# A change to a kernel

A Trainium2 kernel in raw Bass. Each change is traced through the code before it is run; then its result is given, and at the end why.

## The inputs

From the reference program:

~~~python
D_MODEL = 2048
BATCH = 1
SEQ = 512
DEPTH = 1
DEC_BATCH = 1
DEC_SEQ = 256
PAST_LEN = 128
ATTN_HEADS = 16
ATTN_HEAD_DIM = 128
ATTN_WIDTH = ATTN_HEADS * ATTN_HEAD_DIM
DILATED_PATTERNS = ((128, 1), (512, 4), (2048, 16))
N_BUCKETS = 32
BUCKET_MAX_DIST = 1024
SSM_HEADS = 32
SSM_HEAD_DIM = 64
SSM_WIDTH = SSM_HEADS * SSM_HEAD_DIM
SSM_GROUPS = 4
SSM_HEADS_PER_GROUP = SSM_HEADS // SSM_GROUPS
SSM_STATE = 128
CONV_WIDTH = 5
CHUNK = 128
CONV_CH = SSM_WIDTH + 2 * SSM_GROUPS * SSM_STATE
MIX_WIDTH = ATTN_WIDTH + SSM_WIDTH
IN_COLS = 4 * ATTN_WIDTH + SSM_WIDTH + CONV_CH + 2 * SSM_HEADS
EPS = 1e-6
kernel_name = "hybrid_dilated_attn_ssd_encoder"
_drawn_inputs = setup_inputs
def setup_inputs(seed: int = 0) -> dict:
    key = jax.random.key(seed)
    ks = jax.random.split(key, 16)
    f32 = jnp.float32
    dt0 = jnp.exp(jax.random.uniform(ks[8], (DEPTH, SSM_HEADS), f32) * (math.log(0.1) - math.log(0.001))
                  + math.log(0.001))
    dt1 = jnp.exp(jax.random.uniform(ks[9], (DEPTH, SSM_HEADS), f32) * (math.log(0.1) - math.log(0.001))
                  + math.log(0.001))
    return {
        "x_prompt": jax.random.normal(ks[0], (BATCH, SEQ, D_MODEL), f32),
        "x_sample": jax.random.normal(ks[1], (DEC_BATCH, DEC_SEQ, D_MODEL), f32),
        "pre_norm_g": 1.0 + 0.1 * jax.random.normal(ks[2], (DEPTH, D_MODEL), f32),
        "w_in": jax.random.normal(ks[3], (DEPTH, D_MODEL, IN_COLS), f32) * D_MODEL ** -0.5,
        "rel_bias_table": 0.5 * jax.random.normal(ks[4], (N_BUCKETS, ATTN_HEADS), f32),
        "attn_norm_g": 1.0 + 0.1 * jax.random.normal(ks[5], (DEPTH, ATTN_WIDTH), f32),
        "conv_w": jax.random.normal(ks[6], (DEPTH, CONV_WIDTH, CONV_CH), f32) * CONV_WIDTH ** -0.5,
        "conv_b": 0.02 * jax.random.normal(ks[7], (DEPTH, CONV_CH), f32),
        "dt_bias_fwd": dt0 + jnp.log(-jnp.expm1(-dt0)),
        "dt_bias_bwd": dt1 + jnp.log(-jnp.expm1(-dt1)),
        "a_log_fwd": jnp.log(jax.random.uniform(ks[10], (DEPTH, SSM_HEADS), f32, 1.0, 16.0)),
        "a_log_bwd": jnp.log(jax.random.uniform(ks[11], (DEPTH, SSM_HEADS), f32, 1.0, 16.0)),
        "d_skip": 1.0 + 0.1 * jax.random.normal(ks[12], (DEPTH, SSM_HEADS), f32),
        "ssm_norm_g": 1.0 + 0.1 * jax.random.normal(ks[13], (DEPTH, SSM_WIDTH), f32),
        "w_out": jax.random.normal(ks[14], (DEPTH, MIX_WIDTH, D_MODEL), f32) * MIX_WIDTH ** -0.5,
        "post_norm_g": 1.0 + 0.1 * jax.random.normal(ks[15], (DEPTH, D_MODEL), f32),
    }
def setup_inputs(seed=0):
    import zlib
    import numpy as np
    out = dict(_drawn_inputs(seed))
    spreads = {}
    factors = {'conv_b': 2.956}
    for name, (base, spread) in spreads.items():
        noise = np.random.default_rng([zlib.crc32(name.encode()), seed]).standard_normal(out[name].shape)
        drawn = base * np.exp(spread * noise) if base else spread * noise
        out[name] = __import__('jax').numpy.asarray(drawn.astype(out[name].dtype))
    for name, factor in factors.items():
        out[name] = (out[name] * factor).astype(out[name].dtype)
    return out
~~~

## The kernel

This version passes the check below. Parts that the changes do not touch are left out, as marked.

~~~python
import math
from contextlib import ExitStack
import numpy as np
import concourse.bass as bass
from concourse import mybir
P = 128
D_MODEL = 2048
SEQ, DEC_SEQ = 512, 256
T = SEQ + DEC_SEQ
HEADS, HEAD_DIM = 16, 128
WINDOWS = ((128, 1), (512, 4), (2048, 16))
N_BUCKETS, BUCKET_MAX_DIST = 32, 1024
# ... lines 13 to 27 left out
Q_MADE = [_i for _i in range(HEADS) if _i == 0 or _i % 4]
STREAM = [("k", 0)]
for _i in range(1, HEADS):
    STREAM += [("k", _i)] if _i in Q_MADE else [("q", _i), ("k", _i)]
STREAM += [("za", HEADS - 1), ("zs", HEADS - 1)]
# ... lines 33 to 38 left out
assert STREAM_CHUNKS == NCH + IT_CHUNKS * HEADS
# ... lines 40 to 49 left out
NP = Z_P + HEADS - 1
# ... lines 51 to 84 left out
NBW = D_MODEL // NB
# ... lines 86 to 125 left out
def encoder(nc, x_prompt, x_sample, pre_g, w_in, rel_table, attn_g, conv_w, conv_b, dtb_f, dtb_b,
# ... lines 127 to 132 left out
    with ctx:
# ... lines 134 to 286 left out
        strip_out = sem("strip_out")
# ... lines 288 to 362 left out
        LAST = HEADS - 1
# ... lines 364 to 376 left out
        def _(pool):
# ... lines 378 to 397 left out
                if n:
                    pool.wait_ge(sum_e_out, 16 * n)
                load(second[1], BLOCK_GROUPS[step][1], k, c, sum_e_in)
            def add(buf, other):
                nc.gpsimd.tensor_tensor(buf, buf, other, ALU.add).then_inc(sum_done, 1)
            def store(buf, n, q, gone):
                step, k, c = turns[n]
                pool.wait_ge(sum_done, 4 * n + q + 1)
                row = ((step * 4 + (0, 2, 1, 3)[q]) * GRP + k) * P
                pool.dma_start(t_scr[row:row + P, c:c + SUM_COLS], buf).then_inc(gone, 16)
            pool.wait_ge(cb_stored, 16 * SSM_GROUPS)
            pool.wait_ge(half_done, HP)
            load_first(0)
            load_third(0)
            load_first(1)
            for n in range(SUM_TURNS):
                (a, b), (d, e) = first[n % 2], second
                pool.wait_ge(sum_a_in[n % 2], 32 * (n // 2) + 32)
                add(a, b)
                store(a, n, 0, sum_a_out[n % 2])
                load_fourth(n)
                pool.wait_ge(sum_d_in, 16 * n + 16)
                add(b, d)
                add(d, a)
                store(b, n, 1, sum_a_out[n % 2])
                store(d, n, 2, sum_d_out)
                pool.wait_ge(sum_e_in, 16 * n + 16)
                add(e, d)
                store(e, n, 3, sum_e_out)
                if n + 2 < SUM_TURNS:
                    load_first(n + 2)
                if n + 1 < SUM_TURNS:
                    load_third(n + 1)
            for i in range(2):
                pool.wait_ge(sum_a_out[i], 16 * SUM_TURNS)
            pool.wait_ge(sum_d_out, 16 * SUM_TURNS)
            pool.wait_ge(sum_e_out, 16 * SUM_TURNS)
            nc.gpsimd.memset(tap_a[:, 0:2], 0.0).then_inc(sum_done, 1)
            nc.gpsimd.memset(tap_b[:, P + 2:P + 6], 0.0).then_inc(sum_done, 1)
            nc.gpsimd.memset(tap_b[:, P + 6 + DEC_SEQ:], 0.0).then_inc(sum_done, 1)
            pool.wait_ge(sum_done, 4 * SUM_TURNS + 3)
            pool.wait_ge(c1_out, 16 * QQ_P)
            pool.wait_ge(c2_out, 16 * QQ_P)
            for h in range(HEADS):
                rows = zx_scr[(ZX_XS + h) * P:(ZX_XS + h + 1) * P, :]
                if h > 0:
                    pool.wait_ge(xc_out, XC_OUT + 48 * h)
                pool.dma_start(tap_a[:, 2:HALF_T + 4], rows[:, 0:HALF_T + 2]).then_inc(xc_in, 16)
                pool.dma_start(tap_b[:, 0:P + 2], rows[:, HALF_T - 2:SEQ]).then_inc(xc_in, 16)
                pool.dma_start(tap_b[:, P + 6:P + 6 + DEC_SEQ], rows[:, SEQ:T]).then_inc(xc_in, 16)
                pool.wait_ge(xc_silu, XC_SILU + h + 1)
                pool.dma_start(rows[:, 0:HALF_T], tap_a[:, 2:HALF_T + 2]).then_inc(xc_out, 16)
                pool.dma_start(rows[:, HALF_T:SEQ], tap_b[:, 2:P + 2]).then_inc(xc_out, 16)
                pool.dma_start(rows[:, SEQ:T], tap_b[:, P + 6:P + 6 + DEC_SEQ]).then_inc(xc_out, 16)
            def store_att(a):
                pool.wait_ge(att_gated, a + 1)
                pool.dma_start(u_scr[a * P:(a + 1) * P, :], za).then_inc(ua_stored, 16)
            def store_y(a):
                pool.wait_ge(y_gated, a + 1)
                pool.dma_start(u_scr[(a + HEADS) * P:(a + HEADS + 1) * P, :], x_of(a)).then_inc(ys_stored, 16)
            def load_er(a):
                if a > 0:
                    pool.wait_ge(off_read, 2 * a)
                for h in range(2):
                    pool.dma_start(er[64 * h:64 * h + 64, :].rearrange("p (d n) -> p d n", d=2)[:, :, P:T],
                                   er_scr.rearrange("(d h) t -> d (h t)", d=2)[:, (2 * a + h) * T + P:(2 * a + h + 1) * T]
                                   .partition_broadcast(64)).then_inc(er_in, 16)
            def load_cb_across(g):
                if g > 0:
                    pool.wait_ge(off_read, 8 * g)
                pool.dma_start(cb[:, 0:PAIRS * P], cb_scr[g * P:(g + 1) * P, 0:PAIRS * P]).then_inc(cb_in, 16)
            def load_cb_within(g):
                if g > 0:
                    pool.wait_ge(wmat_done, 4 * g)
                pool.dma_start(cb[:, PAIRS * P:], cb_scr[g * P:(g + 1) * P, PAIRS * P:]).then_inc(cb_own_in, 16)
            def load_q(i):
                if i > 0:
                    pool.wait_ge(sscores_ready, i)
                pool.dma_start(raw_qk[:, T:2 * T], zx_scr[(ZX_Q + i) * P:(ZX_Q + i + 1) * P, :]).then_inc(q0_in, 16)
            pool.wait_ge(pads, 3)
# ... lines 478 to 488 stand in the diff
                load_er(a)
# ... lines 490 to 497 stand in the diff
        def _(sp):
            def load_x(t):
                src = x_prompt[0, t * P:(t + 1) * P, :] if t < PCH else x_sample[0, (t - PCH) * P:(t - PCH + 1) * P, :]
                sp.dma_start(x_rows[t], src).then_inc(x_in[t], 16)
            def load_dt(c):
                src = w_rows[:, c * KC:(c + 1) * KC, COL_DT:COL_DT + 64]
                sp.dma_start(w_raw[:, c, :].rearrange("p (k n) -> p k n", k=KC)[:, :, 0:64], src).then_inc(w_in_s[c], 16)
            load_x(0)
            sp.dma_start(ident, squares[:, 0:P]).then_inc(small_in, 16)
            sp.dma_start(par_a, conv_w[0].rearrange("k (t p) -> (k t) p", p=P)).then_inc(small_in, 16)
            r = 0
            for v in (conv_b, pre_g, attn_g, ssm_g):
                n = v.shape[1] // P
                sp.dma_start(par_b[r:r + n, :], v[0].rearrange("(t p) -> t p", p=P)).then_inc(small_in, 16)
                r += n
            for t in range(1, 4):
                load_x(t)
            for c in range(NCH):
                load_dt(c)
            load_x(4)
            load_x(5)
            def load_w(n, col, c, rows=None):
                k0 = (c if rows is None else rows) * KC
                src = w_rows[:, k0:k0 + KC, ds(col, P)]
                sp.wait_ge(w_lo_done, n - NCH + 1)
                sp.dma_start(w_raw[:, c, :].rearrange("p (k n) -> p k n", k=KC), src).then_inc(w_in_s[c], 16)
            sp.dma_start(sq_c[:, P:], squares[:, P:]).then_inc(hot_in, 16)
            sp.dma_start(table[0:32, :], rel_table).then_inc(hot_in, 16)
            sp.dma_start(hot, hots).then_inc(hot_in, 16)
            for c in range(NCH):
                load_w(NCH + c, COL_B, c)
            for c in range(2):
                load_w(2 * NCH + c, COL_C, c)
            sp.wait_ge(brow_read, 2)
            sp.dma_start(brow_scr, brow).then_inc(brow_out, 16)
            sp.wait_ge(xt_done, 2 * KT)
            for q, v in enumerate((dtb_f, dtb_b)):
                sp.dma_start(dtb_row[:, 32 * q:32 * q + 32], v.partition_broadcast(P).rearrange("p a b -> p (a b)")
                             ).then_inc(row_in, 16)
            for q, v in enumerate((alog_f, alog_b)):
                sp.dma_start(a_row[:, 32 * q:32 * q + 32], v.partition_broadcast(P).rearrange("p a b -> p (a b)")
                             ).then_inc(row_in, 16)
            sp.dma_start(skip_row, d_skip.partition_broadcast(P).rearrange("p a b -> p (a b)")).then_inc(row_in, 16)
            for c in range(2, NCH):
                load_w(2 * NCH + c, COL_C, c)
            with sp.Fori(1, SSM_GROUPS) as g:
                gcol = sp.snap(g * P)
                for j, base in enumerate((COL_B, COL_C)):
                    for c in range(NCH):
                        load_w(NCH + 2 * NCH * g + NCH * j + c, gcol + base, c)
            for m in range(WIN * NCH):
                j, c = divmod(m, NCH)
                load_w(win_chunk(m), COL_V + j * P, c)
            def load_raw(q, p, kind, after=None, count=None):
                kh, n = divmod(q, 2)
                dst = (raw_a, raw_b, raw_c, raw_d)[q]
                pitch, cols, _ = PAIR_KINDS[kind]
                src = w_rows[:, kh * HK:(kh + 1) * HK, ds(p * pitch + cols[n], P)]
                if after is not None:
                    sp.wait_ge(after, count)
                sp.dma_start(dst.rearrange("p (k n) -> p k n", k=HK), src).then_inc(raw_in[q], 16)
            def store_c1(p, kind):
                pitch, _, rows = PAIR_KINDS[kind]
                dst = zx_scr[ds(p * pitch + rows[0], P), :]
                sp.wait_ge(comb_done, 3 * p + 3)
                sp.dma_start(dst, c1_buf).then_inc(c1_out, 16)
            def store_c2(p, kind):
                pitch, _, rows = PAIR_KINDS[kind]
                dst = zx_scr[ds(p * pitch + rows[1], P), :]
                sp.wait_ge(c21_done, p + 1)
                sp.dma_start(dst, c2_buf).then_inc(c2_out, 16)
            def pair_transfers(p, before, this, after):
                if before is not None:
                    store_c2(p - 1, before)
                load_raw(0, p + 1, after, wsum_done, 4 * p + 4)
                load_raw(1, p + 1, after, w_lo_done, half_of(p, 10))
                load_raw(2, p + 1, after, w_lo_done, half_of(p, 12))
                load_raw(3, p + 1, after, w_lo_done, half_of(p, 14))
                store_c1(p, this)
            sp.wait_ge(rows_stored, 48)
# ... lines 578 to 608 left out
            sp.wait_ge(xc_out, XC_OUT + 48 * HEADS)
# ... lines 610 to 621 left out
            sp.wait_ge(sscores_ready, HEADS)
            sp.dma_start(raw_qk[:, :].rearrange("p (k t) -> p k t", k=GRP),
                         u_scr[g0 * P:(g0 + GRP) * P, :].rearrange("(k p) t -> p k t", p=P)).then_inc(u_first_in, 16)
            sp.wait_ge(vt_ready, 2 * HEADS)
            sp.wait_ge(pv_ready, 2 * HEADS)
# ... lines 627 to 662 left out
            sp.wait_ge(ua_stored, 16 * HEADS)
# ... lines 664 to 704 left out
        def _(pe):
# ... lines 706 to 752 left out
            def gemm_half(n, tile, parity, half, between=None):
                if half == 0 and (not isinstance(tile, int) or tile >= 2):
                    pe.wait_ge(tile_out, tile - 1)
                for c in (2 * half, 2 * half + 1):
# ... lines 757 to 769 left out
                    if last is not None:
                        last.then_inc(w_used, 1)
                    if between is not None and c % 2 == 0:
# ... lines 773 to 805 left out
            def bc_tiles(g, post):
                for half in range(4):
                    gemm_half(NCH + 2 * NCH * g + NCH * (half // 2), 1 + 2 * g + half // 2, 1 - half // 2, half % 2)
                    if post is None and half == 1:
                        dt_transposes()
                    if post is None and half == 3:
                        dt_cumulate()
                    if post is not None and half == 2:
                        cb_prompt(post)
                    if post is not None and half == 3:
# ... lines 816 to 946 left out
            def across_chunks(a):
# ... lines 948 to 950 left out
                if a < LAST:
# ... lines 952 to 1038 left out
            def head(a):
# ... lines 1040 to 1053 left out
                if a < LAST:
# ... lines 1055 to 1057 left out
            for a in range(HEADS):
                head(a)
            def part(par, slot, bank, t, at=0, n=NBW):
# ... lines 1061 to 1067 left out
            def sums_of_squares(j):
                if j == STAT_FIRST:
                    pe.wait_ge(ssum_ready, 1)
                elif j == STAT_ATT:
                    pe.wait_ge(att_gated, HEADS)
# ... lines 1073 to 1088 left out
            def first_step():
                sums_of_squares(STAT_ATT)
                for nb in range(1, NB):
                    pe.wait_ge(w2_lo_done, nb)
                    for t in range(TT):
                        pe.wait_ge(acc_added, (nb - 1) * TT + (t + 1))
                        part(0, nb % 2, t, t)
# ... lines 1096 to 1144 left out
            def last_step():
                for n, (nb, t, _, c0, cols) in enumerate(LAST_ORDER):
# ... lines 1147 to 1153 left out
                    part(0, w2_slot(UNITS - NB + nb), n % TT, t, c0 - nb * NBW, cols)
            for k in range(GRP):
                pe.wait_ge(m_lo_done, k + 1)
                pe.wait_ge(w2_piece_lo, k + 1)
                for t in ((2, 3, 0, 1) if k == 0 else range(4)):
                    if k == 0 and t % 2 == 0:
                        pe.wait_ge(tile_out, tile_of(("zs", "za")[t // 2], LAST) + 1)
# ... lines 1161 to 1167 left out
            within_chunks(LAST)
            pe.wait_ge(off_read, 2 * HEADS)
            part(0, 0, 4, 4)
            pe.wait_ge(diag_read, HEADS)
            sums_of_squares(STAT_FIRST)
            part(0, 0, 5, 5)
# ... lines 1174 to 1177 left out
        def _(act):
# ... lines 1179 to 1242 left out
                    silu(bcT[q], bc_conv[q], bc_silu)
                    act.wait_ge(bc_silu, 2 * post + q + 1)
                    nc.scalar.activation(bcT_hi[q][:, :], bcT[q], ACT.Copy).then_inc(bc_hi_done, 1)
            def bc_steps(g, post):
                for s in range(4):
                    for m in (2 * s + 4, 2 * s + 5):
                        split_hi(NCH + 2 * NCH * g + m, m % NCH, 1 + 2 * g + m // NCH)
                    if s == 1:
                        tile_ready(1 + 2 * g)
                        if post is not None:
                            act.wait_ge(bc_conved, 2 * post + 1)
                        else:
                            act.wait_ge(pads, 2)
                        tile_padded(1, bc_raw[0])
                        if post is not None:
                            silu_of_bc(post)
                        else:
                            act.wait_ge(row_in, 80)
                            nc.scalar.activation(a_row, a_row, ACT.Exp).then_inc(a_exp, 1)
                            act.wait_ge(dt_exp_arg, 1)
                            nc.scalar.activation(du, du, ACT.Exp).then_inc(dt_exp, 1)
                    if s == 3:
                        tile_ready(2 + 2 * g)
                        if post is not None:
                            act.wait_ge(bc_conved, 2 * post + 2)
                        tile_padded(0, bc_raw[1])
                        if post is not None:
                            store_cb(post)
                            act.wait_ge(cb_stored, 16 * post + 16)
                        else:
                            rows_and_coefs()
            def rows_and_coefs():
                act.wait_ge(adt_ready, 1)
                nc.scalar.activation(log_dt, dt_nat, ACT.Ln).then_inc(dt_log, 1)
                act.wait_ge(cum_ready, 2)
                nc.scalar.activation(loc_rows[:, 0:SEQ], ps[0:64, 5, :], ACT.Copy).then_inc(rows_read, 1)
                nc.scalar.activation(loc_rows[:, SEQ:T], ps[0:64, 6, 0:DEC_SEQ], ACT.Copy).then_inc(rows_read, 1)
                act.wait_ge(rows_read, 2)
                nc.scalar.activation(er_rows, loc_rows, ACT.Exp).then_inc(rows_read, 1)
                act.dma_start(loc_scr, loc_rows).then_inc(rows_stored, 16)
                act.wait_ge(rows_read, 3)
                act.dma_start(er_scr[0:32, P:T], er_rows[32:64, 0:T - P]).then_inc(rows_stored, 16)
                act.dma_start(er_scr[32:64, P:T], er_rows[0:32, P:T]).then_inc(rows_stored, 16)
                act.wait_ge(cum_ready, 3)
                nc.scalar.activation(coef4, ps[:, 7, 0:PAIRS * 32].rearrange("p (r q h) -> p r q h", q=16, h=2), ACT.Exp
                                     ).then_inc(coef_exp, 1)
            for s in range(2):
                for m in (2 * s + 4, 2 * s + 5):
                    split_hi(m, m % NCH, m // NCH)
                if s == 1:
                    tile_ready(0)
                    for b in range(2):
                        out = nc.scalar.activation(dtT[:, b * HALF_T:(b + 1) * HALF_T], ps[0:64, b, 0:HALF_T], ACT.Copy)
                        if b:
                            out.then_inc(dt_out, 1)
                    act.wait_ge(dt_out, 1)
                    nc.scalar.activation(cur[0:1, 120:121], cur[0:1, 114:115], ACT.Copy).then_inc(tile_out, 1)
            def make_strips(h, part):
                n = P // 4
                act.dma_start(strip_scr[h * P:(h + 2) * P, :].rearrange("(h p) t -> h p t", h=2)[:, part * n:(part + 1) * n, :],
                              bass.AP(brow_scr.tensor, h * BROW + P - 1 - part * n, [[BROW, 2], [-1, n], [1, STRIP]])
                              ).then_inc(strip_out, 16)
            act.wait_ge(brow_out, 16)
            for part in range(4):
                make_strips(0, part)
            bc_steps(0, None)
            with act.Fori(0, SSM_GROUPS - 1) as g:
                bc_steps(g + 1, g)
            last = SSM_GROUPS - 1
            def silu_of_gates(a):
                for dst, came in ((za, za_in), (zs, zs_in)):
                    act.wait_ge(came, 16 * a + 16)
                    nc.scalar.activation(dst, dst, ACT.Silu).then_inc(z_silu, 1)
            def exp_of_decays(a):
                act.wait_ge(decay_arg, a + 1)
                nc.scalar.activation(decay, decay, ACT.Exp).then_inc(decay_exp, 1)
            def load_decays(a, d):
                if a > 0 and d == 1:
                    act.wait_ge(wmat_done, a)
                act.dma_start(decay[:, 2 * T * d:2 * T * (d + 1)].rearrange("p (o n) -> p o n", o=1),
# ... lines 1323 to 1329 stand in the diff
            def load_xs(i):
                act.wait_ge(xc_out, XC_OUT + 48 * (i + 1))
                if i > 1:
                    act.wait_ge(ys_stored, 16 * (i - 1))
                elif i == 1:
                    act.wait_ge(xs_in, 16)
                else:
                    act.wait_ge(pads, 3)
                load_zx(x_of(i), ZX_XS, i, xs_in)
            def square_first(k):
                if k == 1:
                    act.wait_ge(u_first_in, 16)
                    act.wait_ge(biased, 6 * HEADS)
                    act.wait_ge(y_gated, HEADS - 1)
                if k == 3:
                    act.wait_ge(usq_added, 2)
                nc.scalar.activation(usq_first[(k + 1) % 2], u_first[k], ACT.Square).then_inc(usq_done, 1)
            def load_head(a):
                act.wait_ge(diag_ready, 2 * a)
                load_decays(a, 0)
            def exp_of_scores(a):
                act.wait_ge(negmax, 2 * a + 1)
                for t in range(PCH):
                    nc.scalar.activation(probs[:, t * SEQ:(t + 1) * SEQ], probs[:, t * SEQ:(t + 1) * SEQ], ACT.Exp,
                                         bias=nmx[:, t:t + 1], accum_out=lsum[:, t:t + 1]).then_inc(probs_exp, 1)
            def exp_of_sample(a):
                act.wait_ge(negmax, 2 * a + 2)
                for t in range(2):
                    nc.scalar.activation(probs_s[:, t * DEC_SEQ:(t + 1) * DEC_SEQ],
                                         probs_s[:, t * DEC_SEQ:(t + 1) * DEC_SEQ], ACT.Exp,
                                         bias=nmx[:, PCH + t:PCH + t + 1],
                                         accum_out=lsum[:, PCH + t:PCH + t + 1]).then_inc(probs_exp, 1)
            def load_behind_scores(a):
                if a < LAST:
                    if a == 0:
                        load_v(1)
                    load_strip(a + 1)
                    if a > 0:
                        act.wait_ge(ua_stored, 16 * a)
                        act.wait_ge(y_gated, a)
                    load_zx(za, ZX_ZA, a, za_in)
                    load_zx(zs, ZX_ZS, a, zs_in)
                    if a == 0:
                        load_xs(1)
            def q_rounded(i):
                if i in Q_MADE:
                    act.wait_ge(q0_in, 16 * q_loads(i))
                    nc.scalar.activation(q_hi[:, :], raw_qk[:, T:2 * T], ACT.Copy, scale=Q_SCALE).then_inc(qk_hi_done, 1)
                else:
                    tile_ready(tile_of("q", i))
                    act.wait_ge(sscores_ready, i)
                    tile_hi(parity_of("q", i), q_hi, Q_SCALE)
            def k_rounded(i):
                tile_ready(tile_of("k", i))
                if i > 0:
                    act.wait_ge(sscores_ready, i)
                tile_hi(parity_of("k", i), k_hi, 1.0)
            def probs_rounded(a):
                for b in range(PCH):
                    act.wait_ge(pt_ready, 4 * a + b + 1)
                    nc.scalar.activation(pT_hi[:, b * SEQ:(b + 1) * SEQ], ps[:, 4 + b, :], ACT.Copy
                                         ).then_inc(pt_out, 1)
            def sample_rounded(a):
                act.wait_ge(pts_ready, a + 1)
                nc.scalar.activation(pTs_hi[:, :], ps[:, 4, :], ACT.Copy).then_inc(pts_out, 1)
            def load_v(i):
                for half in range(2):
                    act.dma_start(v_part[half], zx_scr[(ZX_V + i) * P:(ZX_V + i + 1) * P,
                                                       half * HALF_T:(half + 1) * HALF_T]).then_inc(v_in, 16)
            def attended(a):
                act.wait_ge(pv_ready, 2 * a + 1)
                nc.scalar.activation(oT[:, 0:SEQ], ps[:, 5, :], ACT.Copy).then_inc(o_out, 1)
            def x_turned(a):
                for half, bank in ((0, 7), (1, 4)):
                    act.wait_ge(xt_ready, 2 * a + half + 1)
                    nc.scalar.activation(x_tok[:, half * HALF_T:(half + 1) * HALF_T], ps[:, bank, 0:HALF_T],
                                         ACT.Copy).then_inc(xt_out, 1)
            def attended_sample(a):
                act.wait_ge(pv_ready, 2 * a + 2)
                nc.scalar.activation(oT[:, SEQ:T], ps[:, 6, 0:DEC_SEQ], ACT.Copy).then_inc(o_out, 1)
            def squared(a):
                act.wait_ge(o_out, 2 * a + 2)
                if a > 0:
                    act.wait_ge(att_gated, a)
                nc.scalar.activation(sqT[:, 0:T], oT, ACT.Square).then_inc(o_sq, 1)
            def v_rounded(i):
                for half, bank in ((0, 5), (1, 6)):
# ... lines 1417 to 1425 stand in the diff
            def t_hi_of(n, dst, src):
                act.wait_ge(t_sum, n)
                nc.scalar.activation(dst, src, ACT.Copy).then_inc(t_hi_done, 1)
            def half_hi(p, pp, n):
                src = (raw_a, raw_e, raw_a, raw_c, raw_b, raw_c, raw_d)[n // 2][:, (n % 2) * KC * P:(n % 2 + 1) * KC * P]
                if n // 2 in (0, 3, 6):
                    act.wait_ge(raw_in[{0: 0, 3: 2, 6: 3}[n // 2]], 16 * p + 16)
                else:
                    act.wait_ge(wsum_done, 4 * p + {1: 1, 2: 3, 4: 2, 5: 4}[n // 2])
                if isinstance(p, int) and HP * p + n < NCH:
                    if n == NCH - 1:
                        act.wait_ge(tile_done, CONV_TILES)
                    else:
                        act.wait_ge(w_used, (CONV_TILES - 1) * (NCH - 1) + n + 1)
                else:
                    act.wait_ge(half_done, HP * p + (n - NCH + 1))
                nc.scalar.activation(w_hi[:, n_slot(n, pp), :], src, ACT.Copy).then_inc(w_hi_done, 1)
            def snapshot(p, pp, b, halves, dst):
                act.wait_ge(half_done, HP * p + halves)
                nc.scalar.activation(dst, ps[:, bank_of(pp, b), 0:HALF_T], ACT.Copy).then_inc(snap_done, 1)
            def c21_of(p, pp):
                act.wait_ge(half_done, HP * p + HP)
                nc.scalar.activation(c2_buf[:, 0:HALF_T], ps[:, bank_of(pp, 0), 0:HALF_T], ACT.Copy
                                     ).then_inc(c21_done, 1)
            act.wait_ge(h_lo_done, 2 * KT)
            for q, h in enumerate((h_hi, h_lo)):
                act.dma_start(y12_scr[q * P:(q + 1) * P, :].rearrange("p (k t) -> p k t", k=HK),
                              h_block(h, 0, 1).bitcast(f32)).then_inc(y12_out, 16)
            for s in range(2 * WIN):
                for m in (2 * s + 4, 2 * s + 5):
                    if m < WIN * NCH:
                        split_hi(win_chunk(m), m % NCH, PRO_TILES + m // NCH)
                if s == 1:
                    silu_of_bc(last)
                if s == 3:
                    store_cb(last)
                if s == 2 * WIN - 1:
                    half_hi(0, 0, 1)
                    half_hi(0, 0, 2)
                if s % 2:
                    w = s // 2
                    tile_ready(PRO_TILES + w)
                    if w >= 2:
                        act.wait_ge(win_out[w % 2], 16 * (w // 2))
                    tile_into(PRO_TILES + w, (1 + w) % 2, win_buf[w % 2])
                    act.wait_ge(tile_out, PRO_TILES + w + 1)
                    act.dma_start(zx_scr[w * P:(w + 1) * P, :], win_buf[w % 2]).then_inc(win_out[w % 2], 16)
                if s == 2:
                    t_hi_of(1, t_hi[0][:, :], stage[:, T_LO[0]:T_LO[0] + HT])
                if s == 3:
                    act.wait_ge(pcb_ready, 5 * SSM_GROUPS)
                    t_hi_of(2, t_hi[2][:, :], stage[:, T_LO[2]:T_LO[2] + HT])
                if s == 4:
                    half_hi(0, 0, 0)
                    act.wait_ge(cb_stored, 16 * SSM_GROUPS)
                    t_hi_of(3, t_hi[1][:, :], stage[:, T_LO[1]:T_LO[1] + HT])
            def silu_of_tile(h):
                act.wait_ge(conved, h + 1)
                nc.scalar.activation(tap_a[:, 2:HALF_T + 2], ps[:, 6, 0:HALF_T], ACT.Silu)
                nc.scalar.activation(tap_b[:, 2:P + 2], ps[:, 7, 0:P], ACT.Silu)
                nc.scalar.activation(tap_b[:, P + 6:P + 6 + DEC_SEQ], ps[:, 7, P + 4:P + 4 + DEC_SEQ], ACT.Silu
                                     ).then_inc(xc_silu, 1)
            def pair(p, pp, h=None):
                first = isinstance(p, int) and p == 0
                for n in range(3 if first else 0, HP):
# ... lines 1491 to 1496 stand in the diff
                        if not first:
                            act.wait_ge(c1_out, 16 * p)
                        snapshot(p, pp, 0, 2, c1_buf[:, 0:HALF_T])
                    if n == 6:
                        if not first:
                            act.wait_ge(c2_out, 16 * p)
                        else:
                            act.wait_ge(win_out[0], 16 * ((WIN + 1) // 2))
                        snapshot(p, pp, 2, 4, c2_buf[:, HALF_T:T])
                    if n == 8:
                        snapshot(p, pp, 0, 6, c1_buf[:, HALF_T:T])
                    if first and n == 9:
                        t4 = stage[:, T_LO[1]:T_LO[1] + HT].rearrange("p (k t) -> p k t", t=HALF_T)
                        for q in range(2):
                            ks = slice(q * HK // 2, (q + 1) * HK // 2)
                            t_hi_of(4, h_block(h_hi, 0, 1)[:, ks, :], t4[:, ks, :])
            pair(0, 0)
            pair(1, 1)
            with act.Fori(1, Z_P // 2) as g:
                pair(2 * g, 0)
                pair(2 * g + 1, 1)
            for p in range(Z_P // 2 * 2, NP):
                pair(p, p % 2, p - Z_P + 1)
            def split_first(m):
                last_in_slot = [n for n in range(HP) if n_slot(n, LAST_PP) == m][-1]
                act.wait_ge(w_in_s[m], 16 * CONV_TILES + 16)
                act.wait_ge(half_done, HTOT - HP + last_in_slot + 1)
                nc.scalar.activation(w_hi[:, m, :], w_raw[:, m, :], ACT.Copy).then_inc(w_hi_done, 1)
            split_first(0)
            split_first(1)
            c21_of(NP - 1, LAST_PP)
            act.wait_ge(y12_in, 32)
            nc.scalar.activation(h_block(h_hi, 0, 1), stage[:, T_HI[0]:T_HI[0] + HT].rearrange("p (k t) -> p k t", t=HALF_T), ACT.Copy
                                 ).then_inc(y12_back, 1)
            split_first(2)
            split_first(3)
            act.wait_ge(pads, 3)
            act.wait_ge(xc_out, XC_OUT + 48 * HEADS)
            load_v(0)
            load_strip(0)
            load_decays(0, 0)
            load_decays(0, 1)
            load_xs(0)
            stream_hi(4)
            stream_hi(5)
            q_rounded(0)
            stream_hi(6)
            stream_hi(7)
            v_rounded(0)
            k_rounded(0)
            nc.scalar.activation(cur[0:1, 120:121], ident[0:1, 1:2], ACT.Exp)
            def head(a):
                i, m = a + 1, NCH + IT_CHUNKS * a + NCH
                if a > 0:
                    load_head(a)
                exp_of_scores(a)
                stream_hi(m)
                exp_of_sample(a)
                probs_rounded(a)
                exp_of_decays(a)
                load_behind_scores(a)
                stream_hi(m + 1)
                stream_hi(m + 2)
                sample_rounded(a)
                if a % 4 == 0:
                    k_rounded(i)
                attended(a)
                attended_sample(a)
                x_turned(a)
                if a % 4 == 3:
                    q_rounded(i)
                v_rounded(i)
                if a % 4 == 0:
                    q_rounded(i)
                squared(a)
                if a % 4 == 1:
                    q_rounded(i)
                if a % 4 == 2:
                    k_rounded(i)
                    q_rounded(i)
                if a > 0:
                    load_xs(i)
                if i < LAST:
# ... lines 1580 to 1588 left out
            for a in range(HEADS - 1):
# ... lines 1590 to 1598 left out
            def last_gate_used(c):
                act.wait_ge(w_used, tile_of("zs", LAST) * (NCH - 1) + c + 1)
# ... lines 1601 to 1609 left out
            load_head(LAST)
            exp_of_scores(LAST)
            stream_hi(STREAM_CHUNKS - 1)
            exp_of_sample(LAST)
            probs_rounded(LAST)
            exp_of_decays(LAST)
            sample_rounded(LAST)
# ... lines 1617 to 1621 left out
            attended(LAST)
            attended_sample(LAST)
            x_turned(LAST)
            act.wait_ge(ua_stored, 16 * LAST)
            tile_ready(tile_of("za", LAST))
            tile_into(tile_of("za", LAST), parity_of("za", LAST), za, ACT.Silu)
            squared(LAST)
# ... lines 1629 to 1632 left out
            act.wait_ge(tile_done, tile_of("zs", LAST) + 1)
            act.wait_ge(usq_added, 3)
            tile_into(tile_of("zs", LAST), parity_of("zs", LAST), zs, ACT.Silu)
# ... lines 1636 to 1736 left out
        def _(dve):
# ... lines 1738 to 1873 left out
            def locs_and_coefs():
# ... lines 1875 to 1883 left out
                for h in range(2):
                    part = slice(64 * h, 64 * h + 64)
                    did(copy(skip_cols[part, :], skip_row[part, :].rearrange("p (t h) -> p h t", h=2)[:, h, :]))
# ... lines 1887 to 1891 left out
            def bc_steps(g, post):
                for s in range(4):
                    if post is not None and s == 0:
# ... lines 1895 to 1897 left out
                    if post is None:
# ... lines 1899 to 1902 left out
                    if post is not None:
# ... lines 1904 to 1956 left out
            def weighted_decays(a):
                dve.wait_ge(decay_exp, a + 1)
                dve.wait_ge(cb_own_in, 16 * (a // 4) + 16)
                for d in range(2):
                    part = decay[:, 2 * T * d:2 * T * (d + 1)].rearrange("p (h n) -> p h n", h=2)
                    own = cb[:, PAIRS * P + T * d:PAIRS * P + T * (d + 1)]
                    tt(part, part, own.unsqueeze(1).broadcast_to([P, 2, T]), ALU.mult)
# ... lines 1964 to 2020 left out
            def probs_lo(a):
                dve.wait_ge(pt_ready, 4 * a + 4)
                for b in range(PCH):
                    part = slice(b * SEQ, (b + 1) * SEQ)
                    dve.wait_ge(pt_out, 4 * a + b + 1)
                    nc.vector.tensor_tensor(pT_lo[:, part], ps[:, 4 + b, :], pT_hi[:, part].bitcast(f32), ALU.subtract
# ... lines 2027 to 2040 left out
            def v_lo_of(i):
                for half, bank in ((0, 5), (1, 6)):
                    part = slice(half * HALF_T, (half + 1) * HALF_T)
                    dve.wait_ge(vt_out, 2 * i + half + 1)
                    nc.vector.tensor_tensor(v_lo[:, part], ps[:, bank, 0:HALF_T], v_hi[:, part].bitcast(f32), ALU.subtract
# ... lines 2046 to 2049 left out
            def attention_gated(a):
                dve.wait_ge(o_sq, a + 1)
                settle()
                if a < LAST:
                    dve.wait_ge(z_silu, 2 * a + 1)
                else:
                    dve.wait_ge(tile_out, tile_of("za", LAST) + 1)
# ... lines 2057 to 2067 left out
            def skip_added(a):
# ... lines 2069 to 2072 left out
                for part, tmp in ((slice(0, HALF_T), ytmp[:, 0:HALF_T]), (slice(HALF_T, SEQ), ytmp[:, T - P:T]),
                                  (slice(SEQ, T), ytmp_s)):
                    did(nc.vector.scalar_tensor_tensor(y[:, part], y[:, part], skip, tmp, ALU.mult, ALU.add))
# ... lines 2076 to 2082 left out
            def y_gated_by(a):
                dve.wait_ge(diag_read, a + 1)
                if a < LAST:
                    dve.wait_ge(z_silu, 2 * a + 2)
                else:
                    dve.wait_ge(tile_out, tile_of("zs", LAST) + 1)
# ... lines 2089 to 2191 left out
            def pair(p, pp, h=None):
                for n in range(HP):
# ... lines 2194 to 2201 left out
                    if n in TAP_AT and h is not None:
# ... lines 2203 to 2236 left out
            def head(a):
# ... lines 2238 to 2253 left out
                if a == LAST:
# ... lines 2255 to 2259 left out
                if a == LAST:
# ... lines 2261 to 2264 left out
                if a == LAST:
# ... lines 2266 to 2284 left out
            for a in range(HEADS):
# ... lines 2286 to 2305 left out
            square_added(LAST)
            attention_gated(LAST)
            across_read(LAST)
            add_square_first(3)
            skip_added(LAST)
            y_summed(LAST)
            y_gated_by(LAST)
            w2_split(1)
            dve.wait_ge(ua_stored, 16 * HEADS)
            dve.wait_ge(ys_stored, 16 * HEADS)
# ... lines 2316 to 2343 left out
            def normalise(n, group, k, row=None, times=1):
# ... lines 2345 to 2347 left out
                if row is None:
# ... lines 2349 to 2528 left out
~~~

## The check

Each version is built for the chip and then run in the instruction-level simulator with its race detector on. The run must end, and the outputs must be finite and agree with the reference within bounds. A version can fail by a data race, a semaphore race, a deadlock, NaN or inf, wrong values, a read of memory that it has not written, or a refusal by the build. The simulator fills memory that was never written with NaN and refuses most reads of bytes that still belong to an earlier tile.

## Change 1, to the kernel above

~~~diff
--- before.py
+++ after.py
@@ -478,11 +478,11 @@
             load_q(0)
             for a in range(HEADS):
                 pool.wait_ge(decay_in[0], 16 * a + 16)
+                if a % 4 == 0:
+                    load_cb_within(a // 4)
                 if a > 0:
                     store_att(a - 1)
                     store_y(a - 1)
-                if a == 0:
-                    load_cb_within(0)
                 if a % 4 == 0:
                     load_cb_across(a // 4)
                 pool.wait_ge(pt_ready, PCH * a + PCH)
@@ -490,8 +490,6 @@
                 if a + 1 in Q_MADE:
                     pool.wait_ge(pts_ready, a + 1)
                     load_q(a + 1)
-                if a % 4 == 3 and a < LAST:
-                    load_cb_within(a // 4 + 1)
             store_att(LAST)
             store_y(LAST)
         @block.sync
@@ -1323,7 +1321,7 @@
                               loc_scr.rearrange("(d h) t -> d (h t)", d=2)[d:d + 1, a * 2 * T:(a + 1) * 2 * T]
                               .partition_broadcast(P)).then_inc(decay_in[d], 16)
             def load_strip(i):
-                act.wait_ge(strip_out, 64 * (i // 2) + 64)
+                act.wait_ge(strip_out, 32 * HEADS)
                 act.dma_start(strip, strip_scr[i * P:(i + 1) * P, :]).then_inc(strip_in, 16)
             def load_zx(dst, base, i, done):
                 act.dma_start(dst, zx_scr[(i + base) * P:(i + base + 1) * P, :]).then_inc(done, 16)
@@ -1417,9 +1415,6 @@
                     act.wait_ge(vt_ready, 2 * i + half + 1)
                     nc.scalar.activation(v_hi[:, half * HALF_T:(half + 1) * HALF_T], ps[:, bank, 0:HALF_T],
                                          ACT.Copy).then_inc(vt_out, 1)
-                if i + 2 < HEADS:
-                    for part in range(2):
-                        make_strips(i // 2 * 2 + 2, 2 * (i % 2) + part)
             def stream_hi(m):
                 if m < STREAM_CHUNKS:
                     split_hi(chunk_at(m), m % NCH, CONV_TILES + m // NCH)
@@ -1491,6 +1486,9 @@
                     half_hi(p, pp, n)
                     if n == 12 and h is not None:
                         silu_of_tile(h)
+                    if n == 6 and h is not None and h + 2 < HEADS:
+                        for part in range(2):
+                            make_strips(h // 2 * 2 + 2, 2 * (h % 2) + part)
                     if n == 2 and not first:
                         c21_of(p - 1, 1 - pp)
                     if n == 4:
~~~

### Trace

1. The diff, hunk by hunk.
 - Hunk 1 (pool, head loop): `load_cb_within(a // 4)` now runs at a = 0, 4, 8, 12, after the `decay_in[0]` wait and before `store_att(a - 1)`. It touches `cb[:, PAIRS * P:]`, `wmat_done` and `cb_own_in`.
 - Hunk 2 (pool): the issue of `load_cb_within(a // 4 + 1)` at the end of trips a = 3, 7, 11 is removed.
 - Hunk 3 (act): `load_strip` waits for `32 * HEADS` = 512 on `strip_out` instead of `64 * (i // 2) + 64`.
 - Hunk 4 (act): `make_strips` is removed from `v_rounded`.
 - Hunk 5 (act): two `make_strips` are added per `pair` call at n == 6, when `h is not None and h + 2 < HEADS`. They touch `strip_scr`, `brow_scr` and `strip_out`.

2. Count and order of the cb loads. Before: group 0 in trip 0, then groups 1, 2, 3 at the ends of trips 3, 7, 11. After: groups 0, 1, 2, 3 in trips 0, 4, 8, 12. There are four DMAs either way, so `cb_own_in` runs 16, 32, 48, 64. DVE waits for `16 * (a // 4) + 16`: 16 for heads 0 to 3, 32 for heads 4 to 7, 64 for heads 12 to 15. Each value is exactly the sum of all loads up to that group. Could a later load fill in for an earlier one? Load g waits for `wmat_done` at 4g. Those increments come from heads that waited for the full count of load g-1, so two such loads are never in flight together.

3. Overwriting the group still in use. At a = 4 `load_cb_within(1)` executes `pool.wait_ge(wmat_done, 4 * g)`, so heads 0 to 3 have finished their multiply by `own`. The wait lives inside the helper and moved with it. The increment itself is in left-out lines, but the same count guarded the earlier issue point, and the new point only lies later in pool's program. For g = 0 the order stays `decay_in[0]` at 16, within(0), across(0), since no store runs at a = 0. Nothing new overlaps.

4. Can the later issue close a cycle? At a = 4, pool needs `decay_in[0]` at 80. That DMA comes from `load_head(4)`, which waits for `diag_ready` at 8, two per earlier head; group 1 of the cb is not needed for that. Next, `wmat_done` at 4 needs heads 0 to 3 only, which use group 0. DVE's `weighted_decays(4)` waits for `decay_exp` at 5, and that exponential already needs head 4's decays to have been loaded. So the new prerequisite of the cb load is one that its consumer had anyway. The trips at 8 and 12 have the same form, with `decay_in[0]` at 144 and 208 and `wmat_done` at 8 and 12.

5. Stores behind the moved load. At a = 4 `store_att(3)` and `store_y(3)` now follow the wait for `wmat_done` at 4. In the old order that wait stood at the end of trip 3, also before these stores, so no store gained a prerequisite. `load_cb_across(1)` still follows the stores. No circle here.

6. Which h values does `pair` receive? The last loop runs p from `Z_P // 2 * 2` to NP - 1 = Z_P + 14, with h = p - Z_P + 1. The last h is 15. The first is 0 if Z_P is odd and 1 if it is even. The value of Z_P is in left-out lines. `silu_of_tile(h)` is called only from `pair` with a non-None h, and pool makes a turn for every h in `range(HEADS)`, each needing `xc_silu` at `XC_SILU + h + 1`. The passing kernel must therefore visit h = 0, whose tile needs its own Silu. That gives odd Z_P and h = 0 to 15. A tally agrees: 16 x tiles, 13 made q, 16 v, less WIN, make 2 * Z_P; WIN = 3, which would fit the s == 4 branch, gives Z_P = 21, though WIN is not printed.

7. Coverage of the strips. h = 0 gives `make_strips(2, 0)` and `(2, 1)`; h = 1 gives `(2, 2)` and `(2, 3)`; h = 6 gives `(8, 0)` and `(8, 1)`; h = 13 gives `(14, 2)` and `(14, 3)`; h = 14 and 15 give none. The row range ends at (14 + 2) * P = 16 * P, which is in bounds. Together with the four startup parts of heads 0 and 1, every part of every pair of heads is written once, with the same arguments as from `v_rounded(0..13)`.

8. The count 512. Startup adds 4 * 16 = 64 and the pairs add 14 * 2 * 16 = 448, so the total is 512 = 32 * 16. `load_strip(0)` stands after all `pair` calls on act, so all 32 DMAs are issued before the wait, and none depends on a later act instruction. Is it a partial count that mixed completions could meet? The Trainium skill's page "DMA: Bandwidth & Descriptors" says completion is not FIFO and only the full increments mean that the data landed. 512 is the sum of every full increment, so no other combination reaches it. For i = 15 the value is the same 512, already reached. `load_strip(1)` no longer relies on any intermediate level.

9. Source of the added DMAs. They read `brow_scr`, written by sp with `.then_inc(brow_out, 16)`. Act executed `act.wait_ge(brow_out, 16)` before the first `make_strips`, and the pairs follow in act's program. Source and destination are both DRAM and there is no cast, so an act-issued DMA is legal. Each destination is rows that nothing printed reads before `load_strip`. Whether `strip_scr` shares bytes with another scratch is in left-out lines.

10. Neighbours at n == 6. The DMAs are issued after `half_hi(p, pp, 6)` and before the `c2_out` wait and snapshot. They neither read nor write `w_hi`, `c2_buf` or PSUM. n = 6 is reached because `range(HP)` also reaches n = 12. The Fori bodies call `pair` with h None, so no unrolled increment falls inside a runtime loop. `make_strips` is defined earlier in the same act function, and the local `part` clobbers nothing printed in `pair`.

11. What the removal from `v_rounded` takes away: no waits, only DMAs. Its `vt_ready` waits and `vt_out` increments stay, so the values DVE's `v_lo_of` waits for are unchanged.

12. Weighing. The riskiest new access is the earlier write of `strip_scr` for heads 2 to 15 during the pairs. It is closed towards its source by `act.wait_ge(brow_out, 16)` and towards its reader by `act.wait_ge(strip_out, 32 * HEADS)`, whose count matches exactly. The moved cb load keeps its `wmat_done` guard and makes no cycle. What remains is a hidden alias of `strip_scr` or the parity of Z_P, and the latter is implied by the sixteen Silu turns. The forecast is that the version passes.

Verdict before the run: it passes the check (chance of passing: 88 in 100).

### Result

The version passed the check. It also gave the right result on a Trainium2 chip.

## Why change 1 passed

A near version failed with a semaphore race:

~~~text
SemaphoreRace: Activation (I-12442) waits for semaphore $109 strip_out >= 64, which can be met by Activation (I-10965) (incremented it to 16), Activation (I-10966) (incremented it to 32), Activation (I-10967) (incremented it to 48), Activation (I-10968) (incremented it to 64) and also by Activation (I-12219) (incremented it to 464), Activation (I-12220) (incremented it to 480), Activation (I-12277) (incremented it to 496), Activation (I-12278) (incremented it to 512): on hardware the wait may pass after either.
~~~

From that version to this one:

~~~diff
--- before.py
+++ after.py
@@ -1322,5 +1322,5 @@
                               .partition_broadcast(P)).then_inc(decay_in[d], 16)
             def load_strip(i):
-                act.wait_ge(strip_out, 64 * (i // 2) + 64)
+                act.wait_ge(strip_out, 32 * HEADS)
                 act.dma_start(strip, strip_scr[i * P:(i + 1) * P, :]).then_inc(strip_in, 16)
             def load_zx(dst, base, i, done):
~~~

The change issues every strip DMA before the first `load_strip`. `make_strips` leaves `v_rounded` and runs inside `pair` at `n == 6`, so `strip_out` collects 4 startup DMAs plus 14 × 2 from the pairs. That is 32 × 16 = 512.

The passing kernel kept `64 * (i // 2) + 64` sound by issue order. At `load_strip(0)` only the four startup DMAs had been issued (64). At `load_strip(2)` the four from `v_rounded(0)` and `v_rounded(1)` had joined them (128). The odd waits repeated a value already passed.

With all 32 issued before the first wait, 64 no longer names the first four. The near version has the moved DMAs but keeps the old wait. Its message says `strip_out >= 64` can be met by the increments to 16 through 64 and also by those to 464 through 512, the last ones issued. The DMA page gives the reason: completion is not FIFO per issuing engine, so later transfers can supply the count while rows that `load_strip(0)` reads are unwritten.

`act.wait_ge(strip_out, 32 * HEADS)` is the one differing line. It asks for the sum of all increments, which no subset reaches. The moved `load_cb_within` keeps its `pool.wait_ge(wmat_done, 4 * g)`.

The trace in hindsight. The forecast was right. Step 8 decided it: 64 + 448 = 512, every DMA is issued before the wait, and only the full total proves that all landed. The near version's fault is that its 64 is not that total. Step 6 inferred from the sixteen Silu turns that `Z_P`, whose value is in left-out lines, is odd; the message's last increments, two pairs ending at 480 and 512, agree with the total of 32 DMAs, and the pass agrees with full strip coverage. Step 3 rested on left-out `wmat_done` increments, and step 9 left open whether `strip_scr` shares bytes. The simulator's pass shows no such race there, and the chip run gave the right result.

To carry over. When DMAs on one semaphore are moved ahead of the waits that read it, recount what has been issued at each wait. An intermediate threshold holds only if each increment it does not count is ordered after the wait or after the increments it counts, or if it was already passed; otherwise wait for the full total, as here, or give the DMAs in flight separate semaphores.
